# A change to a kernel

A Trainium2 kernel in raw Bass. Each change is traced through the code before it is run; then its result is given, and at the end why.

## The inputs

From the reference program:

~~~python
D_MODEL = 1024
BATCH = 1
SEQ = 256
DEPTH = 2
HEAD_DIM = 64
A_HEADS = 8
A_KV = 2
B_HEADS = 8
B_KV = 2
C_HEADS = 16
D_FF = 2816
GRID_W = 64
Q_BLOCK = 128
WINDOW = 128
NA_KH = 8
NA_KW = 16
ROPE_THETA = 10000.0
EPS = 1e-6
EVEN_IN = (A_HEADS + 2 * A_KV + B_HEADS + 2 * B_KV) * HEAD_DIM
EVEN_OUT = (A_HEADS + B_HEADS) * HEAD_DIM
ODD_IN = 3 * C_HEADS * HEAD_DIM
ODD_OUT = C_HEADS * HEAD_DIM
NEG_INF = -1e30
DEPTH_2 = 1
N_META = 16
BLK = 128
META_BLK = BLK
MLA_HEADS = 6
MLA_Q_RANK = 256
MLA_KV_RANK = 128
MLA_NOPE = 64
MLA_ROPE = 32
MLA_V = 64
DIFF_HEADS = 4
DIFF_QK = 32
DIFF_V = 2 * DIFF_QK
SWA_HEADS = 6
SWA_KV_HEADS = 2
SWA_HD = 64
REL_BUCKETS = 32
REL_MAX_DIST = 128
N_BIAS_HEADS = DIFF_HEADS + SWA_HEADS
D_FF_2 = -(-(8 * D_MODEL) // (3 * 256)) * 256
NEG_INF_2 = -1e30
D_IN = sum(IN_WIDTHS)
IN_OFFSETS = tuple(sum(IN_WIDTHS[:i + 1]) for i in range(len(IN_WIDTHS) - 1))
D_MIX = MLA_HEADS * MLA_V + DIFF_HEADS * DIFF_V + SWA_HEADS * SWA_HD
def setup_inputs(seed=0):
    out = dict(first_inputs(seed))
    for name, value in second_inputs(seed + 1).items():
        if name != "x":
            out[name + "_2"] = value
    return out
def setup_inputs(seed=0):
    import zlib
    import numpy as np
    out = dict(_drawn_inputs(seed))
    spreads = {}
    factors = {'a_q_norm': 5.744,
     'a_k_norm': 6.304,
     'b_sink': 8.0,
     'c_rel_bias': 2.761,
     'attn_norm_2': 3.943,
     'mla_q_norm_2': 8.0,
     'mla_kv_norm_2': 8.0,
     'diff_lambda_2': 64.0,
     'diff_subln_2': 39.177,
     'swa_sinks_2': 43.236,
     'ffn_norm_2': 4.041,
     'final_norm_2': 8.119}
    for name, (base, spread) in spreads.items():
        noise = np.random.default_rng([zlib.crc32(name.encode()), seed]).standard_normal(out[name].shape)
        drawn = base * np.exp(spread * noise) if base else spread * noise
        out[name] = __import__('jax').numpy.asarray(drawn.astype(out[name].dtype))
    for name, factor in factors.items():
        out[name] = (out[name] * factor).astype(out[name].dtype)
    return out
~~~

## The kernel

This version passes the check below. Parts that the changes do not touch are left out, as marked.

~~~python
import math
from contextlib import ExitStack
import numpy as np
import concourse.bass as bass
from concourse import mybir
F32 = mybir.dt.float32
F32R = mybir.dt.float32r
ACT = mybir.ActivationFunctionType
ALU = mybir.AluOpType
AX = mybir.AxisListType
P = 128
D = 1024
SEQ = 256
TT = SEQ // P
# ... lines 15 to 21 left out
HD = 64
GRID_W = 64
ROWS = SEQ // GRID_W
KH, KW = 8, 16
META = 16
KEYS2 = SEQ + META
KEY_AT = (0, P + META)
META_AT = P
SEEN = (P + META, KEYS2)
# ... lines 31 to 33 left out
N_BIAS = 10
REACH = KEYS2 - 1
NB_DIST = REACH + SEQ + 1
# ... lines 37 to 44 left out
SWA_ORDER = [0, 5, 4, 1, 2, 3]
# ... lines 46 to 51 left out
S_DK, S_DV, S_SK, S_SV, S_CQ, S_CKV, S_KR, S_KRR, S_TMP1, S_TMP2, S_V, S_DO = (
    0, 256, 512, 640, 768, 1024, 1152, 1184, 1312, 1344, 1376, 1760)
WORK = 3872
# ... lines 55 to 59 left out
DIFF_H, DQK = 4, 32
SWA_H = 6
LAM_INIT = 0.8 - 0.6 * math.exp(-0.3 * 0)
# ... lines 63 to 74 left out
    tiles = lambda a: a.reshape(TT, P, -1).transpose(1, 0, 2).reshape(P, -1)
# ... lines 76 to 89 left out
        "ident": np.eye(P), "cos1": tiles(c1), "sin1": tiles(s1),
# ... lines 91 to 125 left out
    def __init__(self, u, q, k, base, rows, bias=None, mask=None, sink=None, t=None, v=None,
                 out=None, diff=None, rot=None):
        self.u, self.q, self.k, self.base, self.rows = u, q, k, base, rows
        self.bias, self.mask, self.sink, self.t, self.v, self.out, self.diff, self.rot = bias, mask, sink, t, v, out, diff, rot
def make_units():
    u = t = b = 0
    even, odd, second = [], [], []
# ... lines 133 to 149 left out
        at = [h in z for z in SWA_PAIRS].index(True)
# ... lines 151 to 157 left out
EVEN_U, ODD_U, SECOND_U = make_units()
LAST_OF_BIAS = {x.bias: x.u for x in ODD_U + SECOND_U if x.bias is not None}
N_BT = 4
N_PB = 4
ALL_UNITS = EVEN_U + ODD_U + SECOND_U
SECOND_PAIRS = [SECOND_U[i:i + 2] for i in range(0, len(SECOND_U), 2)]
# ... lines 164 to 178 left out
def out_bank(un):
    return BANK_NO[chunk_of(un)] % 2
# ... lines 181 to 186 left out
def diff_bank(pair):
    return 2 + BANK_NO["turned", pair] % 2
# ... lines 189 to 198 left out
def build(nc, a, out):
    ctx = ExitStack()
    with ctx:
        def sb(name, shape, dt=F32):
            return ctx.enter_context(nc.sbuf_tensor("sb_" + name, shape, dt))
        def sem(name):
            return ctx.enter_context(nc.semaphore(name))
# ... lines 206 to 213 left out
        work = sb("work", [P, TT, WORK])
# ... lines 215 to 221 left out
        small = sb("small", [P, 640])
        ones = sb("ones", [P, P])[:, :]
# ... lines 224 to 231 left out
        head_gain = sb("head_gain", [P, 2 * HD])
# ... lines 233 to 237 left out
        dist_dram = nc.dram_tensor("dist_dram", [N_BIAS, 2, NB_DIST], F32, kind="Internal").ap()
        near_dram = nc.dram_tensor("near_dram", [16, GRID_W, 2 * ROWS - 1, GRID_W], F32, kind="Internal").ap()
        far_dram = nc.dram_tensor("far_dram", [N_BIAS, SEQ, KEYS2], F32, kind="Internal").ap()
        gu = ctx.enter_context(nc.psum_tensor("gu", [P, 2, 2, 512], F32))
# ... lines 242 to 247 left out
        ident = const_of("ident")
        flat = work[:, :, :].rearrange("p t c -> p (t c)")
        halves = flat[:, 0:1024].rearrange("p (b w c) -> p b w c", b=2, w=2)
        sums = flat[:, 1024:2048].rearrange("p (b w c) -> p b w c", b=2, w=2)
# ... lines 252 to 267 left out
        gain_meta = kt[0:META, 6:10, :].rearrange("p a c -> p (a c)")[:, 0:D]
        def out_pair(kind, pair):
            at = OUT_ORDER[kind].index(pair)
            if at < 3:
                return hid_t[:, at, :, :].rearrange("p s c -> p (s c)")
            if at < 5:
                return out_t[:, at - 3, :]
# ... lines 275 to 280 stand in the diff
            c = 4 * un.out[0] + un.out[1]
            return hrstd[:, c:c + 4:2] if un.out[1] == 0 else hrstd[:, c:c + 3:2]
        def mixed(kind, b):
# ... lines 284 to 289 left out
        sq_sum, mean_sq, rstd = small[:, 0:24], small[:, 24:48], small[:, 48:72]
        hsum, hmean, hrstd = small[:, 72:104], small[:, 104:136], small[:, 136:168]
        neg_max, p_sum, e_sink, p_rcp = (
            small[:, c:c + TT * N_PB].rearrange("p (b t) -> p b t", b=N_PB) for c in range(460, 460 + 4 * TT * N_PB, TT * N_PB))
        sinks, neg_sinks = small[:, 184:198], small[:, 200:214]
        lam_e, lam = small[:, 216:218], small[:, 218:219]
        lam_s = small[:, 220:222]
        minus_half = small[:, 222:223]
        last_means = small[:, 214:216]
        meta_prob = small[:, 512:640].rearrange("p (b h t c) -> p b h t c", b=2, h=2, t=TT)
        lam_in = small[:, 224:352]
        lam_prod = small[:, 352:416]
# ... lines 302 to 308 stand in the diff
        bias_loaded = [sem(f"bias_loaded{i}") for i in range(N_BT)]
        x_loaded, consts_loaded, stored, dist_stored = sem("x_loaded"), sem("consts_loaded"), sem("stored"), sem("dist_stored")
        hi_done, lo_done, block_used = sem("hi_done"), sem("lo_done"), sem("block_used")
        squares, pool_step, rstd_ready, xn_ready = sem("squares"), sem("pool_step"), sem("rstd_ready"), sem("xn_ready")
        x_turned, h_hi, h_split, x_updated = sem("x_turned"), sem("h_hi"), sem("h_split"), sem("x_updated")
        inner_squares, inner_added = sem("inner_squares"), sem("inner_added")
        row_squares = sem("row_squares")
        sums_added, sums_made, mean_ready = sem("sums_added"), sem("sums_made"), sem("mean_ready")
        last_squares, last_gained, low_ready, high_ready, low_stored = (
# ... lines 318 to 324 stand in the diff
        half_copied, gu_summed, tanh_done, gated_ready = sem("half_copied"), sem("gu_summed"), sem("tanh_done"), sem("gated_ready")
        hidden_ready, hidden_hi, hidden_split = sem("hidden_ready"), sem("hidden_hi"), sem("hidden_split")
        y_first, dve_step, y_bank = sem("y_first"), sem("dve_step"), sem("y_bank")
        proj_ready, head_sums, head_rstd, prep_done = sem("proj_ready"), sem("head_sums"), sem("head_rstd"), sem("prep_done")
        meta_ready, job_done, job_copied = sem("meta_ready"), sem("job_done"), sem("job_copied")
        meta_exchanged = sem("meta_exchanged")
        scores_ready, max_ready, exp_ready = sem("scores_ready"), sem("max_ready"), sem("exp_ready")
        probs_ready, probs_turned, probs_t_ready = sem("probs_ready"), sem("probs_turned"), sem("probs_t_ready")
        pv_done, out_hi, out_split = sem("pv_done"), sem("out_hi"), sem("out_split")
        last_gain_loaded = sem("last_gain_loaded")
        q_table_loaded, even_row_made, even_row_copied = sem("q_table_loaded"), sem("even_row_made"), sem("even_row_copied")
        raw_copied, swapped, q_half, q_ready = sem("raw_copied"), sem("swapped"), sem("q_half"), sem("q_ready")
        keys_squared = sem("keys_squared")
# ... lines 338 to 344 stand in the diff
        latent_copied, latent_loaded = sem("latent_copied"), sem("latent_loaded")
        NORMS = [0, 1, 2, 3, 4, 5, 7, 8]
        INDEX = {j: i for i, j in enumerate(NORMS)}
# ... lines 348 to 372 left out
        NORM_OF = {"even": 1, "odd": 4, "second": 7}
        BLOCKS_BEFORE = {1: FIRST[1], 2: FIRST[3], 3: FIRST[4], 4: FIRST[5], 5: FIRST[7], 6: FIRST[8], 7: FIRST[10]}
        def wcol(t, c, w=P):
            return work[:, t, c:c + w]
        def latent_bank(step):
            return step % 2
# ... lines 379 to 385 stand in the diff
            def load(n, slot, src, width):
                if not isinstance(n, int) or n >= RING:
                    sp.wait_ge(lo_done, n - RING + 1)
                dst = w_raw[:, slot, 0:width[0] * width[1]].rearrange("p (k c) -> p k c", k=width[0])
                sp.dma_start(dst, src).then_inc(loaded[slot], 16)
            def ffn_loads(n0, gate, up, down):
# ... lines 392 to 397 left out
                def rows(n, slot, f):
                    src = down[bass.ds(f * P, P), :].rearrange("p (k c) -> p k c", k=1)
# ... lines 400 to 402 left out
                first = 0
                if n0 == 0:
# ... lines 405 to 408 left out
                    first = 1
# ... lines 410 to 477 left out
        def _(pool):
            steps = [0]
            def chain(ins):
                steps[0] += 1
                ins.then_inc(pool_step, 1)
                pool.wait_ge(pool_step, steps[0])
# ... lines 484 to 562 left out
            def axial_keys():
                pool.wait_ge(tables_ready, 1)
                pool.wait_ge(prep_done, 1)
                pool.wait_ge(proj_ready, 2)
                pool.wait_ge(head_rstd, 1)
                parts = lambda z: z.rearrange("p (h a c) -> p h a c", h=2, a=2)
                for t in range(TT):
# ... lines 570 to 577 left out
                    rs = hrstd[:, 16 + 2 * t:18 + 2 * t][:, :, None].broadcast_to([P, 2, HD])
# ... lines 579 to 582 left out
            def query_scales():
# ... lines 584 to 586 left out
                for pair in range(4):
                    pool.wait_ge(head_sums, 2 + pair)
# ... lines 589 to 594 left out
                    nc.gpsimd.tensor_tensor(per_token(hrstd), per_token(hmean), both(r_scale), ALU.mult).then_inc(head_rstd, 1)
            def expand_biases():
# ... lines 597 to 599 left out
                for at, key, n in ((KEY_AT[0], 0, P), (KEY_AT[1], P, P), (META_AT, -META, META)):
                    table_at = 0 if at == META_AT else NB_DIST
                    src = bass.AP(dist_dram.tensor, table_at + REACH + key, [[2 * NB_DIST, N_BIAS], [-1, SEQ], [1, n]])
                    pool.dma_start(far_dram[:, :, at:at + n], src).then_inc(expanded, 16)
            def near_table():
                pool.wait_ge(x_updated, 4 * INDEX[2] + 4)
                n_rows = 2 * ROWS - 1
                for r in range(n_rows):
                    src = bass.AP(a["c_rel_bias"].tensor, (KH - ROWS + r) * 31 + KW - 1, [[15 * 31, 16], [-1, GRID_W], [1, GRID_W]])
                    pool.dma_start(near_dram[:, :, r, :], src).then_inc(near_gathered, 16)
                pool.wait_ge(near_gathered, 16 * n_rows)
                halves_of = [near_rows[GRID_W * i:GRID_W * (i + 1)].rearrange("p h r c -> p h (r c)") for i in range(2)]
                for g in range(2):
# ... lines 613 to 620 left out
                    for r in range(0, 4 * n_rows, 2):
                        nc.gpsimd.tensor_tensor(rows[:, r:r + 2], rows[:, r:r + 2], mask, ALU.add).then_inc(near_masked, 1)
# ... lines 623 to 625 left out
            def query_tables():
                pool.wait_ge(x_turned, 4)
                pool.wait_ge(row_squares, TT)
# ... lines 629 to 635 stand in the diff
                for dst, src in [(meta_x[0:META, :], a["meta_tokens_2"]), (onehot[:, 0:NB_DIST], a["onehot"][:, 0:NB_DIST]),
                                 (far_mask, a["onehot"][0:N_BIAS, NB_DIST:]), (onehot[:, NB_DIST:], a["rel_bias_2"])]:
                    pool.dma_start(dst, src).then_inc(consts_loaded, 16)
                g = a["mla_q_norm_2"][0].rearrange("(k z c) -> k z c", c=1, z=P)
                for dst, src in [(cq_gain_col[:, 0:1], g[0]), (cq_gain_col[:, 1:2], g[1]),
                                 (ckv_gain_col, a["mla_kv_norm_2"][0].rearrange("(z c) -> z c", c=1))]:
                    pool.dma_start(dst, src).then_inc(consts_loaded, 16)
                g = a["a_q_norm"][0].rearrange("(z c) -> z c", c=1)
                for head in range(2):
                    pool.dma_start(q_gain_col[HD * head:HD * head + HD, :], g).then_inc(consts_loaded, 16)
# ... lines 646 to 651 stand in the diff
                sina = table("sina").rearrange("p t (a c) -> p t a c", a=2)
                for i, g in ((0, k_gain),):
                    nc.gpsimd.tensor_tensor(axial[:, 2 * i], table("cosa"), g[:, None, :].broadcast_to([P, TT, HD]), ALU.mult)
# ... lines 655 to 660 left out
                ins.then_inc(tables_ready, 1)
            def load_biases(b0, n):
                pool.wait_ge(expanded, 16 * 3)
                pool.wait_ge(near_stored, 64)
                for b in range(b0, b0 + n):
                    if b >= N_BT:
                        pool.wait_ge(max_ready, LAST_OF_BIAS[b - N_BT] + 1)
                    for i in range(2):
                        if b < 16:
                            dst = bias_t[GRID_W * i:GRID_W * (i + 1), b % N_BT, :, 0:SEQ]
                            src = bass.AP(near_dram.tensor, (b * GRID_W * (2 * ROWS - 1) + ROWS - 1 - i) * GRID_W,
                                          [[(2 * ROWS - 1) * GRID_W, GRID_W], [-2 * GRID_W, TT], [1, SEQ]])
                        else:
                            dst = bias_t[:, b % N_BT, i, 0:SEEN[i]]
                            head = b - 16 if b < 16 + DIFF_H else DIFF_H + SWA_ORDER[b - 16 - DIFF_H]
                            src = far_dram[head, i * P:(i + 1) * P, 0:SEEN[i]]
                        pool.dma_start(dst, src).then_inc(bias_loaded[b % N_BT], 16)
            nc.gpsimd.memset(minus_half, -0.5)
            nc.gpsimd.memset(ones, 1.0).then_inc(ones_set, 1)
# ... lines 680 to 715 left out
            pool.dma_start(gain_last, a["final_norm_2"][None, :].broadcast_to([P, D])).then_inc(last_gain_loaded, 16)
# ... lines 717 to 722 left out
        def _(act):
            def split_hi(n, slot, loads, w=BLK, first=False):
# ... lines 725 to 727 left out
                nc.scalar.activation(w_hi[:, slot, 0:w], w_raw[:, slot, 0:w], ACT.Copy).then_inc(hi_done, 1)
# ... lines 729 to 773 left out
            def meta_to_hi():
                act.wait_ge(meta_turned, 1)
                src = y[:, 2, 0:KT * META].rearrange("p (k c) -> p k c", k=KT)
# ... lines 777 to 799 left out
            def hidden_to_hi(tile, n_free, b, h=None):
# ... lines 801 to 803 left out
                nc.scalar.activation(hid_t[:, b if h is None else h, 0, :], hidden[:, b, :], ACT.Copy).then_inc(hidden_hi, 1)
            def ffn(n0, tile0):
# ... lines 806 to 809 left out
                nc.scalar.activation(rstd_row, y[:, 0, 0:SEQ], ACT.Copy).then_inc(row_copied, 1)
# ... lines 811 to 849 left out
            def exp(un):
# ... lines 851 to 853 left out
                if plain:
                    act.wait_ge(head_rstd, 2 + un.out[0])
# ... lines 856 to 868 left out
            def copy_probs(un):
                act.wait_ge(probs_turned, un.t + 1)
                if un.u >= SECOND_U[0].u:
                    first = un if un.diff or un.t % 2 == 0 else ALL_UNITS[un.u - 1]
                    act.wait_ge(pv_done, first.t)
                elif un.t >= 2:
                    act.wait_ge(pv_done, un.t - 1)
                w = SEQ + P if un.diff else 2 * SEQ
                ins = nc.scalar.activation(prob_t[:, un.t % 2, 0:w], y[:, turn_bank(un), 0:w], ACT.Copy)
                if un.diff:
                    ins = nc.scalar.activation(prob_t[0:META, un.t % 2, 2 * SEQ:], y[0:META, 1 - turn_bank(un), 0:SEQ], ACT.Copy)
                ins.then_inc(probs_t_ready, 1)
            def finish_unit(un):
# ... lines 882 to 889 stand in the diff
            def odd_attention(n):
                for j in range(-2, PAIRS):
                    if j >= 1:
# ... lines 893 to 909 left out
            def latent_copy(step):
                act.wait_ge(latent_made, step + 1)
                bank = gu[:, latent_bank(step), 1, :]
# ... lines 913 to 934 left out
            def second_mix(n0):
# ... lines 936 to 951 left out
                nc.scalar.activation(row6, y[:, 0, SEQ:2 * SEQ], ACT.Copy).then_inc(rows_copied, 1)
                split(5)
                for c in range(2):
                    act.wait_ge(k_turned, c + 1)
                    nc.scalar.activation(kt[:, c, :], y[:, 2 + c, 0:KEYS2], ACT.Copy).then_inc(k_copied, 1)
# ... lines 957 to 960 left out
                for j, pair in enumerate(SECOND_PAIRS):
# ... lines 962 to 979 left out
                    if j == 3:
                        act.wait_ge(k_turned, 3)
                        nc.scalar.activation(kt[:, 2, :], gu[:, 1, 1, 0:KEYS2], ACT.Copy).then_inc(k_copied, 1)
# ... lines 983 to 987 left out
                        split(15)
                    if pair[0].diff:
# ... lines 990 to 1002 stand in the diff
                            for t in range(TT):
                                ins = nc.scalar.activation(to[:, t * w:(t + 1) * w], wcol(t, c0, w), ACT.Square, accum_out=hsum[:, s0 + t:s0 + t + 1])
                            ins.then_inc(head_sums, 1)
                        act.wait_ge(meta_ready, 3)
                        nc.scalar.activation(mwork[0:MROWS, M_SQ:M_SQ + P], mwork[0:MROWS, M_CKV:M_CKV + P], ACT.Square,
                                             accum_out=hsum[0:MROWS, 4:5]).then_inc(head_sums, 1)
# ... lines 1009 to 1016 left out
            def even_mix(n0):
# ... lines 1018 to 1028 left out
                nc.scalar.activation(row6, y[:, 0, 0:SEQ], ACT.Copy).then_inc(even_row_copied, 1)
# ... lines 1030 to 1047 left out
                def keys(i):
# ... lines 1049 to 1051 left out
                    nc.scalar.activation(kt[:, at:at + 2, 0:SEQ], gu[:, 1, 1, :].rearrange("p (a c) -> p a c", a=2), ACT.Copy).then_inc(job_copied, 1)
# ... lines 1053 to 1131 left out
        def _(dve):
            steps = [0]
            def chain(ins):
                steps[0] += 1
                ins.then_inc(dve_step, 1)
                dve.wait_ge(dve_step, steps[0])
# ... lines 1138 to 1153 left out
            def to_x(version, b, scale):
# ... lines 1155 to 1157 left out
                else:
# ... lines 1159 to 1162 left out
                    src = mixed({2: "even", 5: "odd", 7: "second"}.get(version, "ffn"), b)
# ... lines 1164 to 1229 left out
            def meta_to_lo():
                dve.wait_ge(meta_hi, 1)
                src = y[:, 2, 0:KT * META].rearrange("p (k c) -> p k c", k=KT)
# ... lines 1233 to 1323 left out
            def heads_of(c0, n, w=HD):
                return work[:, :, c0:c0 + n * w].rearrange("p t (h c) -> p t h c", c=w)
# ... lines 1326 to 1403 left out
            def turn_rot(i):
# ... lines 1405 to 1407 left out
                tmp = mwork[0:rows, M_ROT:M_ROT + 2 * SEQ]
                chain(nc.vector.scalar_tensor_tensor(out=tmp, in0=gu[0:rows, latent_bank(step), 1, :], scalar=QK ** -0.5,
                                                     in1=rot_table[0:rows, :], op0=ALU.mult, op1=ALU.mult))
                nc.vector.tensor_tensor(qt[0:rows, 8 + i, :], tmp[:, 0:SEQ], tmp[:, SEQ:], ALU.add).then_inc(rot_copied, 1)
            def copy_second_probs(j):
                first, un = SECOND_PAIRS[j]
# ... lines 1414 to 1416 left out
                dve.wait_ge(pv_done, first.t)
                nc.vector.tensor_copy(prob_t[:, un.t % 2, 0:2 * SEQ], y[:, turn_bank(un), :]).then_inc(probs_t_ready, 1)
            def second_mix(n0):
                def split(m):
                    split_any(n0 + AHEAD + m)
                def add_metas(i):
                    parts = [[(1, M_DK, 512, y[:, 1, :])], [(2, M_CKV, 96, gu[:, 0, 1, 416:512]), (3, M_CKV + 96, 64, gu[:, 1, 1, 416:480])],
                             [(4, M_SK, 256, gu[:, 0, 1, 0:256])]][i]
                    for done, c0, w, src in parts:
                        dve.wait_ge(meta_exchanged, done)
                        z = mwork[0:MROWS, c0:c0 + w]
                        nc.vector.tensor_tensor(z, src[0:MROWS, :], z, ALU.add).then_inc(meta_ready, 1)
# ... lines 1429 to 1445 left out
                for j in range(len(SECOND_PAIRS)):
# ... lines 1447 to 1454 left out
                    if j == 3:
                        chunk_out(3, n0)
# ... lines 1457 to 1463 stand in the diff
                    if j not in COPY_BETWEEN:
                        copy_second_probs(j)
                    if j == 4:
# ... lines 1467 to 1473 stand in the diff
                        chunk_out(4, n0)
                    if j + 1 < len(SECOND_PAIRS):
                        for un in SECOND_PAIRS[j + 1]:
                            normalise(un)
                    if j < 3:
# ... lines 1479 to 1495 stand in the diff
                if un.u >= N_PB and ALL_UNITS[un.u - N_PB].diff and not ALL_UNITS[un.u - N_PB].diff[1]:
                    dve.wait_ge(probs_ready, ALL_UNITS[un.u - N_PB + 1].t + 1)
                src = gu[:, un.u % 2, 0, :]
                if un.bias is None and not un.mask:
                    chain(nc.vector.tensor_reduce(neg_max[:, b, :], src.rearrange("p (t c) -> p t c", t=TT), AX.X, ALU.max, negate=True))
                    dve.wait_ge(head_rstd, 2 + un.out[0])
                    nc.vector.tensor_tensor(neg_max[:, b, :], neg_max[:, b, :], query_scale(un), ALU.mult).then_inc(max_ready, 1)
                    return
                if un.bias is not None:
                    dve.wait_ge(bias_loaded[un.bias % N_BT], 32 * (un.bias // N_BT + 1))
                    added = bias_t[:, un.bias % N_BT, :, :]
                else:
                    added = table(un.mask)
                for t in range(TT):
                    w = width_of(un, t)
                    ins = nc.vector.tensor_tensor_reduce(out=prob[:, b, t, 0:w], in0=src[:, score_cols(un, t)], in1=added[:, t, 0:w], scale=1.0, scalar=-3e38,
                                                         op0=ALU.add, op1=ALU.max, accum_out=neg_max[:, b, t:t + 1])
                chain(ins)
                if un.sink is not None:
                    ins = nc.vector.tensor_scalar(neg_max[:, b, :], neg_max[:, b, :], -1.0, neg_sinks[:, un.sink:un.sink + 1], ALU.mult, ALU.min)
                else:
                    ins = nc.vector.tensor_scalar(neg_max[:, b, :], neg_max[:, b, :], -1.0, None, ALU.mult)
                ins.then_inc(max_ready, 1)
# ... lines 1519 to 1551 left out
            def odd_attention(n0, n):
                dve.wait_ge(odd_row_copied, 1)
                for j in range(-2, PAIRS):
# ... lines 1555 to 1567 left out
                    if j < PAIRS - 2:
                        to_heads(2 * j + 5, n0)
                        split_any(n + 1)
# ... lines 1571 to 1602 stand in the diff
                dve.wait_ge(dist_done, 1)
                for c0, c1, bank in ((0, 512, 3), (512, NB_DIST, 1)):
                    nc.vector.tensor_copy(dist_bias[:, 0, c0:c1], y[0:N_BIAS, bank, 0:c1 - c0])
                    ins = nc.vector.tensor_tensor(dist_bias[:, 1, c0:c1], y[0:N_BIAS, bank, 0:c1 - c0], far_mask[:, c0:c1], ALU.add)
# ... lines 1607 to 1662 left out
        def _(pe):
# ... lines 1664 to 1666 left out
            def first_transposes():
                pe.wait_ge(ident_loaded, 16)
                pe.wait_ge(gain_rows_loaded, 16)
                nc.tensor.transpose(gu[:, 1, 1, 0:2 * KT], gain_rows[0:2 * KT, :], ident[0:2 * KT, 0:2 * KT]).then_inc(gain_turned, 1)
# ... lines 1671 to 1941 left out
            def second_chunk(c, n0):
# ... lines 1943 to 1945 left out
                if c == 1:
                    pe.wait_ge(proj_ready, MIX["second"][4] + 1)
                if c == 2:
                    pe.wait_ge(proj_ready, MIX["second"][4] + 3)
# ... lines 1950 to 1953 left out
                for k in range(KT):
                    cols = slice(k * P, (k + 1) * P)
# ... lines 1956 to 1958 left out
                                               start=(k == 0 and i == 0), stop=(k == KT - 1 and i == 2))
                ins.then_inc(block_used, 1)
            def second_keys(dst, c0, m0):
# ... lines 1962 to 1967 stand in the diff
                    pe.wait_ge(k_copied, 2)
                    pe.wait_ge(chunk_ready, 1 + j // 2)
# ... lines 1970 to 1972 left out
                else:
                    pe.wait_ge(latent_copied, j - 1)
                    pe.wait_ge(rot_copied, 1 + (j == 9))
                for un in pair:
                    pe.wait_ge(max_ready, un.u - 1)
                for t in range(TT):
                    for un in pair:
                        rows = slice(un.base, un.base + un.rows)
                        ins = nc.tensor.matmul(gu[:, un.u % 2, 0, score_cols(un, t)], qt[rows, un.q, t * P:(t + 1) * P],
# ... lines 1982 to 1987 stand in the diff
                            rows = slice(un.rot[1], un.rot[1] + ROT)
                            ins = nc.tensor.matmul(gu[:, un.u % 2, 0, score_cols(un, t)], qt[rows, un.rot[0], t * P:(t + 1) * P],
                                                   kt[rows, 6, 0:SEEN[t]], start=False, stop=True, skip_group_check=True)
                            if t == TT - 1:
                                ins.then_inc(scores_ready, 1)
            def second_turn(j):
                units = [un for un in SECOND_PAIRS[j] if un.t is not None]
# ... lines 1995 to 1999 left out
                for t in range(TT):
                    if units[0].diff:
                        src = prob[:, units[0].u % N_PB, t, META_AT:META_AT + META]
                        dst = y[0:META, 1 - turn_bank(units[0]), t * P:(t + 1) * P]
                    else:
                        both = meta_prob[:, META_PROB[units[0].u], :, :, :].rearrange("p h t c -> p (h t c)")
                        src = both[:, t * META:(t + 3) * META]
# ... lines 2007 to 2009 left out
            def second_values(j):
                units = [un for un in SECOND_PAIRS[j] if un.t is not None]
                if j >= 7:
                    pe.wait_ge(latent_copied, len(LATENT_COPIES))
                for un in units:
                    for s_, v_ in bank_waits[un.t]:
                        pe.wait_ge(s_, v_)
# ... lines 2017 to 2027 stand in the diff
                    for un in units:
                        half = slice(HD * un.out[1], HD * un.out[1] + HD)
                        nc.tensor.matmul(y[half, 2 + out_bank(un), q0:SEQ], values_of(un, c), prob_t[:, un.t % 2, at:at + SEQ - q0],
                                         start=(c == 0), stop=False, skip_group_check=True)
                for un in units:
                    half = slice(HD * un.out[1], HD * un.out[1] + HD)
                    rows = slice(32 * un.out[1], 32 * un.out[1] + META)
                    nc.tensor.matmul(y[half, 2 + out_bank(un), 0:SEQ], values_of(un, 2, rows), prob_t[rows, :, 3 * P:4 * P],
                                     start=False, stop=True, skip_group_check=True).then_inc(pv_done, 1)
            def latent(step):
                bank = gu[:, latent_bank(step), 1, :]
# ... lines 2039 to 2042 left out
                else:
                    pe.wait_ge(rot_copied, LATENT_ROTS.index(step - 2) + 1)
                if step < 3:
                    pe.wait_ge(latent_scaled, step + 1)
# ... lines 2047 to 2115 left out
            def pair_values(units):
# ... lines 2117 to 2119 left out
                for c in range(2):
                    for un in units:
                        half = un.out[1]
# ... lines 2123 to 2126 left out
            def odd_attention(n0):
                pair = lambda j: ODD_U[2 * j:2 * j + 2]
# ... lines 2129 to 2219 left out
            def even_mix(n0):
                pair = lambda j: EVEN_U[2 * j:2 * j + 2]
# ... lines 2222 to 2261 left out
            def values_of(un, c, rows=slice(0, META)):
                kind, *z = un.v
                c0, m0 = {"e": (P + 256 * z[0], 0), "o": (0, 0), "d": (S_DV, M_DV), "s": (S_SV, M_SV),
                          "m": (S_V, M_V)}[kind]
                c0, m0 = c0 + HD * z[-1], m0 + HD * z[-1]
                return work[:, c, c0:c0 + HD] if c < 2 else mwork[rows, m0:m0 + HD]
            bank_waits, diff_bank_wait, last_user = {}, {}, {}
            for un in ALL_UNITS:
                if un.u == DIFF_BEFORE:
# ... lines 2271 to 2277 stand in the diff
                waits = []
                if un.u not in PAIR_NO and bank in last_user:
                    waits.append(last_user[bank])
                if un.diff:
                    last_user[bank] = (diff_copied, un.diff[0] + 1)
# ... lines 2283 to 2294 stand in the diff
                for q in second_rows(n0, 0, 4, 512, [(gu[:, 0, t, :], True) for t in range(TT)], [(y[0:MROWS, 1, :], True, 0)]):
                    pass
                second_chunk(0, n0)
# ... lines 2298 to 2306 left out
                for c in range(2):
                    second_keys(y[:, 2 + c, :], S_DK + P * c, M_DK + P * c).then_inc(k_turned, 1)
# ... lines 2309 to 2315 left out
                for j in range(len(SECOND_PAIRS)):
# ... lines 2317 to 2343 left out
                    if j == 3:
                        second_chunk(4, n0)
                    for step in {4: (3, 4, 5), 5: (9,)}.get(j, ()):
# ... lines 2347 to 2353 stand in the diff
                    if j >= 7:
                        half_block(n0 + IN2_BLOCKS, "second", j - 4, (0, 1))
                second_values(len(SECOND_PAIRS) - 1)
            def distance_biases():
                pe.wait_ge(consts_loaded, 16 * N_CONSTS)
# ... lines 2359 to 2412 left out
~~~

## The check

Each version is built for the chip and then run in the instruction-level simulator with its race detector on. The run must end, and the outputs must be finite and agree with the reference within bounds. A version can fail by a data race, a semaphore race, a deadlock, NaN or inf, wrong values, a read of memory that it has not written, or a refusal by the build. The simulator fills memory that was never written with NaN and refuses most reads of bytes that still belong to an earlier tile.

## Change 1, to the kernel above

~~~diff
--- before.py
+++ after.py
@@ -275,6 +275,9 @@
             return act_t[:, at, :]
         def out_of(un):
             return out_pair("odd" if is_odd(un) else "even" if in_pairs(un) else "second", un.out[0])
+        diff_out = work[:, :, S_DO:S_DO + SEQ]
+        diff_sq = work[:, :, S_DK:S_DK + SEQ]
+        diff_sums = gu[:, SECOND_PAIRS[6][0].u % 2, 0, SEEN[0] + SEEN[1]:SEEN[0] + SEEN[1] + TT * DIFF_H]
         def raw_q(c):
             return work[:, 0, E_RAW + SEQ * (c % 2):E_RAW + SEQ * (c % 2) + SEQ]
         def query_scale(un):
@@ -302,7 +305,7 @@
         q_gain_col, q_gain_swap = small[:, 448:449], small[:, 449:450]
         cq_gain_col, ckv_gain_col = small[:, 456:458], small[:, 458:459]
         r_square, r_scale = small[:, 452:454], small[:, 454:456]
-        k_gain, sub_gain = head_gain[:, 0:HD], head_gain[:, HD:2 * HD]
+        k_gain, sub_gain_col = head_gain[:, 0:HD], small[:, 450:451]
         loaded = [sem(f"loaded{i}") for i in range(RING)]
         gain_rows_loaded, gain_turned, gain_ready = sem("gain_rows_loaded"), sem("gain_turned"), sem("gain_ready")
         gains_loaded, ones_set = sem("gains_loaded"), sem("ones_set")
@@ -318,7 +321,7 @@
             sem("last_squares"), sem("last_gained"), sem("low_ready"), sem("high_ready"), sem("low_stored"))
         rows_made, rows_copied, x_scaled = sem("rows_made"), sem("rows_copied"), sem("x_scaled")
         k_turned, k_copied, chunk_ready = sem("k_turned"), sem("k_copied"), sem("chunk_ready")
-        latent_scaled, rot_copied, diff_scaled, diff_turned = sem("latent_scaled"), sem("rot_copied"), sem("diff_scaled"), sem("diff_turned")
+        latent_scaled, rot_copied, diff_scaled, diff_squared = sem("latent_scaled"), sem("rot_copied"), sem("diff_scaled"), sem("diff_squared")
         rot_half, w_qb_loaded = sem("rot_half"), sem("w_qb_loaded")
         meta_squares, meta_rstd, meta_xn_ready, meta_turned = sem("meta_squares"), sem("meta_rstd"), sem("meta_xn_ready"), sem("meta_turned")
         meta_hi, meta_split, out_squares, out_rstd = sem("meta_hi"), sem("meta_split"), sem("out_squares"), sem("out_rstd")
@@ -338,7 +341,7 @@
         qk_ready, odd_row_made, odd_row_copied = sem("qk_ready"), sem("odd_row_made"), sem("odd_row_copied")
         near_gathered, near_loaded, near_masked, near_stored = sem("near_gathered"), sem("near_loaded"), sem("near_masked"), sem("near_stored")
         lam_sums, lam_exp, dist_done, dist_ready = sem("lam_sums"), sem("lam_exp"), sem("dist_done"), sem("dist_ready")
-        tables_ready, diff_hi, diff_split = sem("tables_ready"), sem("diff_hi"), sem("diff_split")
+        tables_ready, diff_hi, diff_split, diff_rows = sem("tables_ready"), sem("diff_hi"), sem("diff_split"), sem("diff_rows")
         row_made, row_copied, scaled = sem("row_made"), sem("row_copied"), sem("scaled")
         expanded, ident_loaded = sem("expanded"), sem("ident_loaded")
         diff_copied, latent_made = sem("diff_copied"), sem("latent_made")
@@ -379,7 +382,7 @@
         def score_cols(un, t):
             at = t * SEQ if un.u < SECOND_U[0].u else t * SEEN[0]
             return slice(at, at + width_of(un, t))
-        N_CONSTS = 24
+        N_CONSTS = 25
         block = ctx.enter_context(nc.Block())
         @block.sync
         def _(sp):
@@ -629,7 +632,7 @@
                 pool.dma_start(q_turned, a["const"][:, N_CONST:N_CONST + N_TURNED]).then_inc(q_table_loaded, 16)
             def load_constants():
                 pool.dma_start(const[:, P:], a["const"][:, P:N_CONST]).then_inc(consts_loaded, 16)
-                for dst, src in [(k_gain, a["a_k_norm"][0]), (sub_gain, a["diff_subln_2"][0]),
+                for dst, src in [(k_gain, a["a_k_norm"][0]),
                                  (sinks[:, 0:8], a["b_sink"][0]), (sinks[:, 8:14], a["swa_sinks_2"][0]),
                                  (lam_in, a["diff_lambda_2"][0].rearrange("a b -> (a b)"))]:
                     pool.dma_start(dst, src[None, :].broadcast_to([P, src.shape[0]])).then_inc(consts_loaded, 16)
@@ -646,6 +649,9 @@
                     for c in range(0, HD, 16):
                         at = HD * head + c
                         pool.dma_start(q_gain_swap[at:at + 16, :], g[c ^ 16:(c ^ 16) + 16, :]).then_inc(consts_loaded, 16)
+                g = a["diff_subln_2"][0].rearrange("(z c) -> z c", c=1)
+                for head in range(2):
+                    pool.dma_start(sub_gain_col[HD * head:HD * head + HD, :], g).then_inc(consts_loaded, 16)
                 pool.dma_start(gain_meta, a["attn_norm_2"][0][None, :].broadcast_to([META, D])).then_inc(consts_loaded, 16)
             def axial_tables():
                 pool.wait_ge(consts_loaded, 16 * N_CONSTS)
@@ -882,8 +888,8 @@
                 if un.diff:
                     act.wait_ge(pv_done, un.t + 1)
                     h = un.diff[0]
-                    dst = work[:, :, S_DO + HD * h:S_DO + HD * h + HD]
-                    nc.scalar.activation(dst, y[:, 2 + out_bank(un), 0:P].rearrange("p (t c) -> p t c", t=TT), ACT.Copy).then_inc(diff_copied, 1)
+                    half = slice(HD * (h % 2), HD * (h % 2) + HD)
+                    nc.scalar.activation(diff_out[half, h // 2, :], y[half, 2 + out_bank(un), 0:SEQ], ACT.Copy).then_inc(diff_copied, 1)
                 elif un.u in PAIR_NO:
                     act.wait_ge(pv_done, un.t + 1)
                     nc.scalar.activation(out_of(un)[:, 0:SEQ], y[:, 2 + out_bank(un), 0:SEQ], ACT.Copy).then_inc(out_hi, 1)
@@ -990,13 +996,13 @@
                         copy_probs(pair[1])
                     else:
                         copy_probs(pair[0])
-                    if j == 6:
-                        for i in range(2):
-                            act.wait_ge(diff_turned, i + 1)
-                            nc.scalar.activation(out_pair("second", 3 + i)[:, 0:SEQ], y[:, diff_bank(i), 0:SEQ], ACT.Copy).then_inc(diff_hi, 1)
                     if j + 1 < len(SECOND_PAIRS):
                         for un in SECOND_PAIRS[j + 1]:
                             exp(un)
+                    if j == 6:
+                        for i in range(2):
+                            act.wait_ge(diff_scaled, i + 1)
+                            nc.scalar.activation(out_pair("second", 3 + i)[:, 0:SEQ], diff_out[:, i, :], ACT.Copy).then_inc(diff_hi, 1)
                     if j == 1:
                         act.wait_ge(proj_ready, used + 2)
                         for c0, w, s0, to in ((S_CQ, 256, 0, q_latent), (S_CKV, P, 2, kv_latent)):
@@ -1457,7 +1463,7 @@
                     if j == 5:
                         turn_rot(1)
                     if j + 1 < len(SECOND_PAIRS):
-                        scores(SECOND_PAIRS[j + 1][0])
+                        scores(SECOND_PAIRS[j + 1][0], diff_sums_out if j == 5 else None)
                         if j in COPY_BETWEEN:
                             copy_second_probs(j)
                         scores(SECOND_PAIRS[j + 1][1])
@@ -1467,7 +1473,7 @@
                         split(15)
                     if j == 6:
                         for i in range(2):
-                            diff_lo(i)
+                            diff_scale(i)
                     if j == 2:
                         chunk_out(2, n0)
                     if j == 3:
@@ -1479,17 +1485,20 @@
                         split(9 + 2 * j)
                     if j == 4:
                         turn_rot(0)
-                        diff_sums()
-                    if j == 5:
-                        diff_scale()
+                        diff_squares()
+                    if j == 6:
+                        for i in range(2):
+                            diff_lo(i)
                     if j in (6, 7):
                         inner_scale(range(4 * (j - 6), 4 * (j - 5)))
                 for un in SECOND_PAIRS[-1]:
                     if un.u in PAIR_NO:
                         pair_lo(un)
-            def scores(un):
+            def scores(un, first=None):
                 b = un.u % N_PB
                 dve.wait_ge(scores_ready, un.u + 1)
+                if first:
+                    first()
                 before = [z.t for z in ALL_UNITS if z.u <= un.u - N_PB and z.t is not None]
                 if before:
                     dve.wait_ge(probs_turned, before[-1] + 1)
@@ -1571,32 +1580,24 @@
                         n += 2
                 pair_lo(ODD_U[-1])
                 return n
-            diff_out = work[:, :, S_DO:S_DO + DIFF_H * HD].rearrange("p t (h c) -> p t h c", c=HD)
-            def diff_sums():
+            def diff_squares():
                 dve.wait_ge(diff_copied, DIFF_H)
-                tmp = heads_of(S_DK, DIFF_H)
-                for i in range(TT):
-                    ins = nc.vector.tensor_tensor(tmp[:, i], diff_out[:, i], diff_out[:, i], ALU.mult)
-                chain(ins)
-                nc.vector.tensor_reduce(hsum[:, 8:16].rearrange("p (t h) -> p t h", t=TT), tmp, AX.X, ALU.add).then_inc(head_sums, 1)
-            def diff_scale():
-                dve.wait_ge(head_rstd, 9)
-                rs = hrstd[:, 8:16].rearrange("p (t h) -> p t h", t=TT)
-                for i in range(TT):
-                    ins = nc.vector.tensor_tensor(diff_out[:, i], diff_out[:, i], rs[:, i, :, None].broadcast_to([P, DIFF_H, HD]), ALU.mult)
-                chain(ins)
-                for i in range(TT):
-                    ins = nc.vector.scalar_tensor_tensor(out=diff_out[:, i], in0=diff_out[:, i], scalar=1.0 - LAM_INIT,
-                                                         in1=sub_gain[:, None, :].broadcast_to([P, DIFF_H, HD]), op0=ALU.mult, op1=ALU.mult)
-                ins.then_inc(diff_scaled, 1)
+                nc.vector.tensor_tensor(diff_sq, diff_out, diff_out, ALU.mult).then_inc(diff_squared, 1)
+            def diff_sums_out():
+                nc.vector.tensor_copy(hsum[:, 8:16], diff_sums).then_inc(head_sums, 1)
+            def diff_scale(i):
+                dve.wait_ge(diff_rows, i + 1)
+                nc.vector.scalar_tensor_tensor(out=diff_out[:, i, :], in0=diff_out[:, i, :], scalar=sub_gain_col,
+                                               in1=y[:, diff_bank(i), 0:SEQ], op0=ALU.mult, op1=ALU.mult).then_inc(diff_scaled, 1)
             def diff_lo(i):
                 dve.wait_ge(diff_hi, i + 1)
                 dst = out_pair("second", 3 + i)
-                nc.vector.tensor_tensor(dst[:, SEQ:], y[:, diff_bank(i), 0:SEQ], dst[:, 0:SEQ].bitcast(F32),
+                nc.vector.tensor_tensor(dst[:, SEQ:], diff_out[:, i, :], dst[:, 0:SEQ].bitcast(F32),
                                         ALU.subtract).then_inc(diff_split, 1)
             def sinks_lambda_distances():
                 dve.wait_ge(consts_loaded, 16 * N_CONSTS)
                 nc.vector.tensor_scalar(neg_sinks, sinks, -1.0, None, ALU.mult)
+                chain(nc.vector.tensor_scalar(sub_gain_col, sub_gain_col, 1.0 - LAM_INIT, None, ALU.mult))
                 lp = lam_in.rearrange("p (a s c) -> p a s c", a=2, s=2)
                 chain(nc.vector.tensor_tensor(lam_prod.rearrange("p (a c) -> p a c", a=2), lp[:, :, 0, :], lp[:, :, 1, :], ALU.mult))
                 nc.vector.tensor_reduce(lam_s, lam_prod.rearrange("p (a c) -> p a c", a=2), AX.X, ALU.add).then_inc(lam_sums, 1)
@@ -1962,6 +1963,15 @@
                 for t in range(TT):
                     nc.tensor.transpose(dst[:, KEY_AT[t]:KEY_AT[t] + P], wcol(t, c0), ident)
                 return nc.tensor.transpose(dst[:, META_AT:META_AT + META], mwork[0:META, m0:m0 + P], ident[0:META, 0:META])
+            def sum_squares():
+                pe.wait_ge(diff_squared, 1)
+                for i in range(2):
+                    for t in range(TT):
+                        for e in range(2):
+                            rows = slice(HD * e, HD * e + HD)
+                            c = DIFF_H * t + 2 * i + e
+                            nc.tensor.matmul(diff_sums[:, c:c + 1], diff_sq[rows, i, t * P:(t + 1) * P], ones[rows, 0:1],
+                                             start=False, stop=True, skip_group_check=True)
             def second_scores(j):
                 pair = SECOND_PAIRS[j]
                 if j < 4:
@@ -1982,6 +1992,8 @@
                                                kt[rows, un.k, 0:SEEN[t]], start=(t == 0), stop=(un.rot is None), skip_group_check=True)
                         if un.rot is None and t == TT - 1:
                             ins.then_inc(scores_ready, 1)
+                    if j == 6 and t == 0:
+                        sum_squares()
                 if pair[0].rot is not None:
                     for t in range(TT):
                         for un in pair:
@@ -2017,11 +2029,11 @@
                 pe.wait_ge(probs_t_ready, units[-1].t + 1)
                 if units[0].diff:
                     un = units[0]
+                    half = slice(HD * (un.diff[0] % 2), HD * (un.diff[0] % 2) + HD)
                     turned = prob_t[:, un.t % 2, :]
-                    for t, c, at in ((0, 0, 0), (0, 2, 2 * SEQ), (1, 0, P), (1, 1, SEQ), (1, 2, 2 * SEQ + P)):
-                        n = P if c < 2 else META
-                        ins = nc.tensor.matmul(y[:, 2 + out_bank(un), t * HD:(t + 1) * HD], turned[0:n, at:at + P],
-                                               values_of(un, c), start=(c == 0), stop=(c == 2))
+                    for c, n, q0, at in ((0, P, 0, 0), (1, P, P, SEQ), (2, META, 0, 2 * SEQ)):
+                        ins = nc.tensor.matmul(y[half, 2 + out_bank(un), q0:SEQ], values_of(un, c), turned[0:n, at:at + SEQ - q0],
+                                               start=(c == 0), stop=(c == 2), skip_group_check=True)
                     ins.then_inc(pv_done, 1)
                     return
                 for c, q0, at in ((0, 0, 0), (1, P, SEQ)):
@@ -2271,7 +2283,7 @@
                     for pair in range(2):
                         bank = BANK_NO["turned", pair] % 2
                         diff_bank_wait[pair] = last_user[bank]
-                        last_user[bank] = (diff_split, pair + 1)
+                        last_user[bank] = (diff_scaled, pair + 1)
                 if un.t is None:
                     continue
                 bank = out_bank(un)
@@ -2283,12 +2295,15 @@
                 elif un.u in PAIR_NO:
                     last_user[bank] = (out_split, PAIR_NO[un.u] + 1)
                 bank_waits[un.t] = waits
-            def turn_diff(pair):
-                pe.wait_ge(diff_scaled, 1)
+            def diff_rstd_rows(pair):
+                pe.wait_ge(head_rstd, 9)
                 pe.wait_ge(*diff_bank_wait[pair])
                 for t in range(TT):
-                    ins = nc.tensor.transpose(y[:, diff_bank(pair), t * P:(t + 1) * P], wcol(t, S_DO + pair * P), ident)
-                ins.then_inc(diff_turned, 1)
+                    for e in range(2):
+                        c = 8 + DIFF_H * t + 2 * pair + e
+                        ins = nc.tensor.matmul(y[HD * e:HD * e + HD, diff_bank(pair), t * P:(t + 1) * P],
+                                               hrstd[:, c:c + 1].broadcast_to([P, HD]), ident, start=True, stop=True, skip_group_check=True)
+                ins.then_inc(diff_rows, 1)
             def second_mix(n0):
                 used = MIX["second"][4]
                 pe.wait_ge(meta_split, 1)
@@ -2347,7 +2362,7 @@
                         latent(step)
                     if j == 6:
                         for pair in range(2):
-                            turn_diff(pair)
+                            diff_rstd_rows(pair)
                         pe.wait_ge(latent_copied, len(LATENT_COPIES))
                         half_block(n0 + IN2_BLOCKS, "second", 0, (0, 1))
                         half_block(n0 + IN2_BLOCKS, "second", 1, (0, 1))
~~~

### Trace

1. Hunks in order.
- Names: `diff_out` = `work[:, :, 1760:2016]`, `diff_sq` = `work[:, :, 0:256]`, `diff_sums` = 8 fp32 columns of a score bank of `gu`.
- `sub_gain` becomes `sub_gain_col = small[:, 450:451]`.
- Semaphores: `diff_turned` renamed `diff_squared`; `diff_rows` added.
- `N_CONSTS` 24 to 25; one broadcast load removed, two column loads added.
- ACT `finish_unit`: copies `y[half, bank, 0:256]` to `diff_out[half, h // 2]`.
- ACT j == 6 block: moved after `exp`, waits `diff_scaled`, reads `diff_out`.
- DVE `second_mix`: `diff_sums_out` at j == 5 inside `scores`, `diff_scale` and later `diff_lo` at j == 6, `diff_squares` at j == 4.
- DVE helpers rewritten; gain column scaled by `1 - LAM_INIT`.
- PE `sum_squares`: 8 matmuls into `diff_sums`, called in `second_scores(6)` after t == 0.
- PE diff values: operands swapped, output on 64 partitions.
- `last_user` uses `diff_scaled`; `turn_diff` becomes `diff_rstd_rows`.

2. Constants. The count is 24 - 1 + 2 = 25, so waiters need 400 on `consts_loaded`. Column 450 lies between `q_gain_swap` (449) and `r_square` (452). Two DMAs fill partitions 0:64 and 64:128. DVE waits for 400, scales in place with `chain`, and is the only later reader. All 128 partitions are written before `diff_scale` reads them.

3. Diff values on PE. For head h, half is 0:64 or 64:128.
- c = 0: q0 = 0, moving `turned[0:128, 0:256]`, output columns 0:256, start.
- c = 1: q0 = 128, moving `turned[:, 256:384]`, output 128:256. `copy_probs` writes w = 384, which covers it.
- c = 2: `turned[0:16, 512:768]` with `mwork[0:16]`, output 0:256; both inputs start at partition 0.
The old tuples agree: key block 0 at offsets 0 and 128, block 1 at 256, meta at 512 and 640. The start clears only the two quadrants written, and the later two add onto set bits. The moving size is at most 256. The bank wait `(diff_copied, h + 1)` is unchanged.

4. ACT copy. h = 0 writes `diff_out[0:64, 0]`, h = 1 `[64:128, 0]`, h = 2 `[0:64, 1]`, h = 3 `[64:128, 1]`. Input and output share partitions. `diff_copied` at 4 means the whole 128 × 2 × 256 view is written. The byte range equals the old `S_DO` range, though h = 0 now spans all 256 columns of t-slot 0; any other user of that range is in left-out lines. `diff_squares` waits for 4 and writes the same `S_DK` range as the old `tmp`.

5. Geometry of `diff_sums`. SEEN = (144, 272), sum 416, so the columns are 416:424 of `gu[:, u % 2, 0]`, with u the first unit of pair 6. Its scores fill 0:144 (t = 0) and 144:416 (t = 1). No overlap, and 424 ≤ 512.

6. Is `start=False` sound there? At t == 0 the unit's score matmul has `start=(t == 0)` on 128 output partitions. The Trainium skill, PSUM page, states that such a matmul clears the written-bits of the whole bank on the quadrants it writes, and that a later matmul without the flag overwrites where the bit is clear. `sum_squares` follows it, so columns 416:424 are overwritten on first touch. c = 4t + 2i + e runs (i0,t0) 0,1; (i0,t1) 4,5; (i1,t0) 2,3; (i1,t1) 6,7: each column once. The t = 1 and rot matmuls carry no start and address other columns. The values are right in program order, with layout (t h) as the old `hsum[:, 8:16]`.

7. Are the eight matmuls kept apart in the bank? `rows = slice(HD * e, HD * e + HD)`: e = 0 reads `diff_sq[0:64]` and `ones[0:64]`, e = 1 reads partitions 64:128. These are two row tiles of 64 rows. Each output is `diff_sums[:, c:c + 1]`, 128 partitions, so all four quadrants of one bank. The inner loop issues e = 0 then e = 1 back to back, with no `then_inc` and no wait after the single `pe.wait_ge(diff_squared, 1)`. The same PSUM page states that different row tiles cannot access one bank at the same time, that software must synchronise them, and that such writes into one bank × quadrant raise the collision error or give silently wrong sums at 1 to 2 columns. Start and end in program order does not keep them from overlapping.
Compare the printed passing code: the pair's scores put its two units, with their own `un.base`, in different banks by `un.u % 2`. The meta matmuls use rows 0:16 and 32:48, but write disjoint halves, hence different quadrants. The new code puts two row tiles of 64 rows on the same bank and quadrants. The first unordered couple is c = 0 and c = 1. Nothing closes it: a bank conflict.

8. Reading the sums. `diff_sums_out` runs at j = 5 after `dve.wait_ge(scores_ready, un.u + 1)` for pair 6's first unit. That increment sits on its t = 1 or last rot matmul, issued after `sum_squares`; the Trainium skill, TensorE page, states that matmuls complete in program order. The read is covered. The partner unit writes the other bank. Reuse of the bank waits on `max_ready`, raised by a later DVE instruction. ACT `exp` waits in left-out lines. `head_sums` gets one increment as before, later.

9. Deadlock? PE `second_scores(6)` needs `diff_squared`, from DVE at the end of j = 4, which needs `diff_copied` 4 as the old `diff_sums` did. `diff_rstd_rows` at PE j = 6 needs `head_rstd` 9, from Pool after `head_sums`, from DVE j = 5, which needs pair 6 scores; DVE normalises pair 6 in j = 5, so those scores precede. DVE j = 6: `diff_scale` needs `diff_rows`, where the old `diff_lo` also needed that PE block. ACT runs `exp` of pair 7, then waits `diff_scaled`; DVE issues `diff_scale` before `normalise`, and `diff_lo` after it. No cycle appears in the printed lines.

10. `diff_rstd_rows`. Stationary is the column broadcast to [128, 64], moving `ident`; out[m, n] = rstd of token n, c = 8 + 4t + 2·pair + e. All use 128 rows, so one row tile. Each starts and nothing accumulates; a later start clears bits, not data. Whether a zero-step stationary builds, the Trainium skill does not say. `diff_scale` has one PSUM tensor input, all from partition 0, and releases the bank by `diff_scaled`. ACT reads `diff_out[:, i]` after `diff_scaled` i + 1; `diff_lo` waits `diff_hi`. The removed `head_rstd` wait on DVE is carried through `diff_rows`.

11. Weighing. Counts, indices and cross-engine waits close. The row-tile conflict of step 7 follows from the printed lines on every run. A build refusal of the zero-step operand would come earlier but rests on nothing shown. The forecast is a PSUM bank conflict in `sum_squares`, between the e = 0 and e = 1 matmuls.

Verdict before the run: it fails with a data race (chance of passing: 35 in 100).

### Result

The version failed with a data race.

~~~text
PsumBankConflict: PSUM bank conflict (core 0): PE WRITE(gu) and the earlier PE WRITE(gu) both use PSUM bank 0, partitions 0-31, and nothing orders them: the earlier instruction is PE instruction #6873 and engine PE is only synchronized with PE instructions through #6859. PSUM collision: two Tensor Engine matmuls from different row tiles (stationary operands at SBUF partitions 0 and 64, tiling mode 64x128) write the same PSUM bank quadrant (partitions 0-127 and 0-127) without ordering. The PE array runs different row tiles of one tiling mode concurrently; on trn2 this is NRT error 1004 (PSUM_COLLISION) at 4 or more fp32 columns per matmul and silently wrong sums at 1-2 columns.
Prior Instruction I-9348 :  PE Matmult wait:S[diff_squared]>=1 out=[dt.float32@gu_set+416:[[2048, 128], [1, 1]]] in=[dt.float32@sb_ones_set:[[128, 64], [1, 1]], dt.float32@sb_work_set:[[7744, 64], [1, 128]]] start_tensor_calc=False stop_tensor_calc=True tile_size=(64, 128) tile_position=(0, 0) 
Current Instruction I-9349 :  PE Matmult out=[dt.float32@gu_set+417:[[2048, 128], [1, 1]]] in=[dt.float32@sb_ones_set+8192:[[128, 64], [1, 1]], dt.float32@sb_work_set+495616:[[7744, 64], [1, 128]]] start_tensor_calc=False stop_tensor_calc=True tile_size=(64, 128) tile_position=(64, 0) 
~~~

## Trying a fix

Step 7 found this: I-9348 and I-9349, its c = 0 and c = 1, write `gu` offsets 416 and 417 from row tiles 0 and 64. If the sums stay on two row tiles in this bank, the repair must order both row changes, including the return to the t = 1 scores, likely on row tile 0.

~~~diff
--- before.py
+++ after.py
@@ -1966,11 +1966,13 @@
             def sum_squares():
                 pe.wait_ge(diff_squared, 1)
-                for i in range(2):
-                    for t in range(TT):
-                        for e in range(2):
-                            rows = slice(HD * e, HD * e + HD)
+                for e in range(2):
+                    rows = slice(HD * e, HD * e + HD)
+                    for i in range(2):
+                        for t in range(TT):
                             c = DIFF_H * t + 2 * i + e
-                            nc.tensor.matmul(diff_sums[:, c:c + 1], diff_sq[rows, i, t * P:(t + 1) * P], ones[rows, 0:1],
-                                             start=False, stop=True, skip_group_check=True)
+                            ins = nc.tensor.matmul(diff_sums[:, c:c + 1], diff_sq[rows, i, t * P:(t + 1) * P], ones[rows, 0:1],
+                                                   start=False, stop=True, skip_group_check=True)
+                    ins.then_inc(diff_squared, 1)
+                    pe.wait_ge(diff_squared, 2 + e)
             def second_scores(j):
                 pair = SECOND_PAIRS[j]
~~~

Four sums run on row tile 0, a completion wait follows, then four on tile 64 and another wait before the t = 1 scores. The increments on `diff_squared` reach 2 and 3 after the wait for 1, so no count is mixed and no new semaphore is needed. The t = 0 score passed beside I-9348, so its tile is likely 0. Remaining risk: a hidden fault in the later `hrstd` rows, or another use of `S_DK` before PE reads it. Chance of passing: 77 in 100.

The patched version passed the check.

The pass confirms that completion waits at the row changes end the reported conflict; the patched version was not run on a chip. The patch cures the fault and keeps the new sums. The last wait also holds back the second unit's t = 1 scores, which go to the other bank. That this wait is needed rests on left-out lines (the first unit's `un.base`), and no run tested it alone.

## Why change 1 failed

The rule comes from the Trainium skill, "PSUM — Partial Sum Buffer": different row tiles may not use one bank × quadrant at once, and software must synchronise them. Before the change, the meta matmuls of `second_values` used two row tiles but wrote disjoint halves, hence different quadrants. A chip would be harmed: by that page, one-column writes of this kind give silently wrong sums.

The trace in hindsight. Step 7 decided it and holds. The doubt of step 10 is settled for the build: the zero-step stationary in `diff_rstd_rows` was accepted, and the patched version keeps it. Steps 4, 8 and 9 rested partly on left-out lines: other users of the `S_DO` range, the waits of `exp`, the place of `second_scores(6)`. The patched version leaves those parts unchanged, and the simulator met no race or deadlock there. The trace named no second fault, and none showed once the first was gone.

To carry over. When a change adds matmuls whose operands start at different partitions (0 and 64 here), check whether neighbouring ones of the same tiling mode write the same PSUM bank and quadrant, even in disjoint columns; PE queue order does not separate row tiles of one tiling mode. Where they do, give each row tile its own bank or quadrant, or group the matmuls by row tile and put a completion wait or an explicit drain between two tiles of one tiling mode that share a bank and quadrant, the change back to the surrounding matmuls included.
